# A change to a kernel

A Trainium2 kernel in raw Bass. Each change is traced through the code before it is run; then its result is given, and at the end why.

## The inputs

From the reference program:

~~~python
D_MODEL = 1024
BATCH = 1
SEQ = 512
DEPTH = 1
N_META = 16
EPS = 1e-6
ATT_HEADS = 8
ATT_HEAD_DIM = 64
ATT_WIDTH = ATT_HEADS * ATT_HEAD_DIM
Q_BLOCK = 128
HGRN_HEADS = 8
HGRN_K = 128
HGRN_V = 128
HGRN_KEY_WIDTH = HGRN_HEADS * HGRN_K
HGRN_WIDTH = HGRN_HEADS * HGRN_V
HGRN_CHUNK = 64
N_GROUPS = 4
EXPERTS_PER_GROUP = 8
N_EXPERTS = N_GROUPS * EXPERTS_PER_GROUP
TOP_K = 2
EXPERT_FF = 512
MOE_BLOCK = 128
IN_SIZES = (ATT_WIDTH, ATT_WIDTH, ATT_WIDTH, ATT_HEADS, HGRN_KEY_WIDTH, HGRN_KEY_WIDTH, HGRN_WIDTH, HGRN_WIDTH, D_MODEL, D_MODEL)
IN_WIDTH = sum(IN_SIZES)
D_FF = 2816
FOURIER_GROUPS = 8
FOURIER_GROUP_DIM = 64
D_FOURIER = FOURIER_GROUPS * FOURIER_GROUP_DIM
D_SCONV = 512
SCONV_WIDTH = 3
DN_HEADS = 4
DN_HEAD_DIM = 128
D_DN = DN_HEADS * DN_HEAD_DIM
DN_CONV_WIDTH = 3
CHUNK = 64
N_BRANCH = 3
PROJ_SIZES = (D_FOURIER, 3 * D_SCONV, 3 * D_DN, D_DN, 2 * DN_HEADS, 2 * DN_HEADS, N_BRANCH * D_MODEL)
_drawn_inputs = setup_inputs
def setup_inputs(seed=0):
    out = dict(first_inputs(seed))
    for name, value in second_inputs(seed + 1).items():
        if name != "x":
            out[name + "_2"] = value
    return out
def setup_inputs(seed=0):
    import zlib
    import numpy as np
    out = dict(_drawn_inputs(seed))
    spreads = {}
    factors = {'hgrn_norm_w': 3.416, 'b_router_group': 6.093, 'b_router_expert': 4.662, 'dn_norm_2': 3.91}
    for name, (base, spread) in spreads.items():
        noise = np.random.default_rng([zlib.crc32(name.encode()), seed]).standard_normal(out[name].shape)
        drawn = base * np.exp(spread * noise) if base else spread * noise
        out[name] = jnp.asarray(drawn.astype(out[name].dtype))
    for name, factor in factors.items():
        out[name] = (out[name] * factor).astype(out[name].dtype)
    return out
~~~

## The kernel

This version passes the check below. Parts that the changes do not touch are left out, as marked.

~~~python
from contextlib import ExitStack
import numpy as np
import concourse.bass as bass
from concourse import mybir
F32 = mybir.dt.float32
F32R = mybir.dt.float32r
I32 = mybir.dt.int32
U32 = mybir.dt.uint32
ALU = mybir.AluOpType
ACT = mybir.ActivationFunctionType
AX = mybir.AxisListType.X
MUL, ADD, SUB, MAX = ALU.mult, ALU.add, ALU.subtract, ALU.max
D, NM, S, L = 1024, 16, 512, 528
HF = 264
FF, NE, EFF = 2816, 32, 512
# ... lines 16 to 21 stand in the diff
SLOT = 2048
NSLOT = 4
BIG = 1e30
SETS = {"log": "natural_log_exp_and_others", "exp": "exp_and_others", "sigmoid": "sigmoid_and_others",
        "silu": "silu_and_others"}
HOLDS = {ACT.Ln: ("log",), ACT.Exp: ("log", "exp"), ACT.Tanh: ("exp", "sigmoid", "silu"), ACT.Sigmoid: ("sigmoid",),
         ACT.Silu: ("silu",)}
VECW = {"mix": 8, "lb": 16, "hn": 1, "ffn": 8, "fin": 8, "g": 48, "sc": 12, "dc": 36, "dn": 1, "fb": 1, "al": 8,
# ... lines 30 to 33 left out
    at, n = {}, 0
    for name, w in widths.items():
        at[name] = n
# ... lines 37 to 82 left out
class Sig:
    def __init__(self, sem, base, engine):
        self.sem, self.base, self.n, self.engine = sem, base, 0, engine
    def next(self):
        self.n += 1
        return self.sem
    def landing(self):
        self.n += 16
        return self.sem
    def at(self, n):
        return self.sem, self.base + n
    def last(self):
        return self.sem, self.base + self.n
class Signals:
    def __init__(self, nc):
        self.nc, self.idle, self.open, self.count = nc, {}, [], 0
    def take(self, engine, name):
        idle = self.idle.setdefault(engine, [])
        if idle:
            sem, base = idle.pop(0)
        else:
            self.count += 1
            sem, base = self.nc.alloc_semaphore(f"{engine}_{name}{self.count}"), 0
        s = Sig(sem, base, engine)
# ... lines 107 to 118 left out
    def pdma(self, name):
        return self.take("pdma", name)
    def close(self, kept=()):
        for s in self.open:
            if s not in kept:
                self.idle[s.engine].append((s.sem, s.base + s.n))
        self.open = list(kept)
class K:
    def __init__(self, nc, a, out):
        self.nc, self.a, self.out = nc, a, out
        self.P, self.V, self.A, self.G, self.SP = nc.tensor, nc.vector, nc.scalar, nc.gpsimd, nc.sync
        self.sig = Signals(nc)
        self.ps = nc.alloc_psum_tensor("ps", [128, 8, 512], F32).ap()
        self.until = [()] * 8
# ... lines 133 to 139 stand in the diff
        self.con_all, self.vec_all = con, vec
        self.con = {n: con[:, CON[n]:CON[n] + w] for n, w in CONW.items()}
        self.vec = {n: vec[:, VEC[n]:VEC[n] + w] for n, w in VECW.items()}
        self.ident = self.con["id"]
        self.wf, self.wr = sb("wf", [128, 8, 8]), sb("wr", [128, 8, 36])
        self.hT = sb("hT", [128, 8, L])
        self.uT, self.ul = self.both("uT", [128, 8, L])
# ... lines 147 to 149 left out
        self.vrow = nc.dram_tensor("vrow", [S, D], F32, kind="Internal").ap()
    def sb(self, name, shape, dt=F32):
        return self.nc.alloc_sbuf_tensor(name, shape, dt).ap()
    def both(self, name, shape, st=None):
        at = -(-self.nc.sbuf_base // 32) * 32
        x = st.enter_context(self.nc.sbuf_tensor(name, shape, F32)).ap() if st else self.sb(name, shape)
        return x, self.nc.alloc_sbuf_tensor_at(name + "r", shape, F32R, offset=at).ap()
    def at(self, name, shape, offset, dt=F32):
        return self.nc.alloc_sbuf_tensor_at(name, shape, dt, offset=offset).ap()
# ... lines 159 to 161 left out
        return self.P.matmul(out, lhsT, rhs, start=start, stop=stop, skip_group_check=True)
# ... lines 163 to 171 left out
    def take(self, *banks):
        for value in dict.fromkeys(v for b in banks for v in self.until[b]):
            self.P.wait_ge(*value)
# ... lines 175 to 184 left out
    def lend(self, more, rounded, *free, last=False):
        for i in range(more.shape[1]):
            self.slots.append((more[:, i, :], rounded[:, i, :]))
            sem, n = self.idle_landed.pop(0) if self.idle_landed else (
                self.nc.alloc_semaphore(f"weights{len(self.landed)}"), 0)
            self.landed.append(sem)
# ... lines 191 to 196 stand in the diff
        self.idle_landed += [(self.landed[s], self.landings[s]) for s in range(first, first + n)]
    def load(self, src, n, *readers_done):
        s = self.order.pop(0)
        self.order.append(s)
        for value in self.reuse[s]:
            self.SP.wait_ge(*value)
        self.SP.dma_start(self.slots[s][0][:, 0:n], src).then_inc(self.landed[s], 16)
        self.reuse[s] = readers_done
        self.landings[s] += 16
        self.places.append((self.slots[s], self.landed[s], self.landings[s]))
        self.loads += 1
    def chunk(self, i):
        return self.places[i][0][0]
    def rounded(self, i):
# ... lines 211 to 217 left out
def after(eng, *values):
    for sem, n in values:
        eng.wait_ge(sem, n)
# ... lines 221 to 245 left out
    ins = []
# ... lines 247 to 259 left out
class Norm:
# ... lines 261 to 263 left out
        sig = k.sig
# ... lines 265 to 302 left out
    def root_act(self, *values, sums=None):
        k, n = self.k, self.n
        src = k.wide(6) if n > 512 else k.ps[:, 6, 0:n]
# ... lines 306 to 309 left out
        k.A.activation(two(rb) if n > 512 else rb, src, ACT.Ln, bias=k.eps[:, 0:1], scale=1.0 / D).then_inc(
# ... lines 311 to 326 left out
class Entry:
    def __init__(self, k, r0, gains, y, hi, lo, ahead):
        self.k, self.r0, self.n, self.gains, self.W = k, r0, L - r0, gains, ahead
        self.y, self.hi, self.lo = y, hi, lo
        sig = k.sig
# ... lines 332 to 364 left out
    def root_act(self):
# ... lines 366 to 369 left out
        k.A.activation(two(rb) if n > 512 else rb, k.wide(6) if n > 512 else k.ps[:, 7, 0:n], ACT.Ln, bias=k.eps[:, 0:1],
                       scale=1.0 / D).then_inc(self.log.next(), 1)
        k.A.wait_ge(*self.log.at(1))
        k.A.activation(rb, rb, ACT.Exp, scale=-0.5).then_inc(self.root.next(), 1)
class Split:
    def __init__(self, k, name):
        self.k, self.place, self.size, self.before = k, [], [], {}
        self.cast, self.rest, self.used = k.sig.act("cast" + name), k.sig.dve("rest" + name), k.sig.pe("used" + name)
# ... lines 378 to 389 left out
    def cast_act(self, i):
        if i < len(self.place):
            self.k.A.wait_ge(*self.k.there(self.place[i]))
# ... lines 393 to 403 left out
        self.before[i] = j
# ... lines 405 to 411 left out
class Parts:
    def __init__(self, k, name):
        self.k, self.high, self.low = k, k.sig.act("high" + name), k.sig.dve("low" + name)
    def high_act(self, src, h, *values, scale=1.0):
        after(self.k.A, *values)
        (self.k.A.copy(h, src) if scale == 1.0 else self.k.A.mul(h, src, scale)).then_inc(self.high.next(), 1)
    def low_dve(self, src, h, l, i, *values, scale=1.0):
# ... lines 419 to 421 left out
        (V.tensor_tensor(l, src, h, SUB) if scale == 1.0 else V.scalar_tensor_tensor(
            out=l, in0=src, scalar=scale, in1=h, op0=MUL, op1=SUB)).then_inc(self.low.next(), 1)
def setup(k):
# ... lines 425 to 429 left out
    k.A.dma_start(k.vec_all, a["vec"]).then_inc(k.ld_vec.landing(), 16)
    for m in range(4):
        k.SP.dma_start(k.hT[:, 2 * m:2 * m + 2, :], a["hT"][:, 2 * m:2 * m + 2, :]).then_inc(k.ld_h[m].landing(), 16)
    k.A.dma_start(k.con_all, a["con"]).then_inc(k.ld_con.landing(), 16)
    k.A.dma_start(k.wf, a["w_f"]).then_inc(k.ld_wf.landing(), 16)
    k.A.dma_start(k.wr, a["w_r"]).then_inc(k.ld_wr.landing(), 16)
# ... lines 436 to 463 left out
class Attention:
    TODO = [(p, j, q) for p in range(4) for j in range(2) for q in range(4)]
    def __init__(self, k, st, norm, parts, oaT):
        self.ahead = None
        self.k, self.norm, self.parts, self.oaT = k, norm, parts, oaT
        sb = lambda name, shape: st.enter_context(k.nc.sbuf_tensor(name, shape, F32)).ap()
# ... lines 470 to 472 left out
        self.prob, self.probT = sb("P", [128, 3, L]), sb("PT", [128, 3, 5, 128])
        self.sm = sb("sm", [128, 3, 4])
        sig = k.sig
        self.forget = sig.pe("forget")
        self.score, self.turned, self.value = sig.pe("score"), sig.pe("turned"), sig.pe("value")
        self.gate_act, self.q_out, self.v_out = sig.act("gate"), sig.act("q"), sig.act("v")
        self.exp, self.turn_act, self.o_out = sig.act("exp"), sig.act("turn"), sig.act("o")
# ... lines 480 to 484 left out
        self.W = Split(k, "a")
# ... lines 486 to 494 left out
        k, P = self.k, self.k.P
# ... lines 496 to 514 left out
        k, W = self.k, self.W
# ... lines 516 to 529 left out
        P = k.P
# ... lines 531 to 537 left out
    def score_pe(self, n):
        k, P = self.k, self.k.P
# ... lines 540 to 550 left out
        k.mm(k.ps[:, b + 1, 0:128], k.ident, k.con["tri"], False, True).then_inc(self.score.next(), 1)
        k.give((b, b + 1), self.exp.at(n + 1))
    def turn_pe(self, n):
        k, P = self.k, self.k.P
# ... lines 555 to 561 left out
    def value_pe(self, n):
        k, P = self.k, self.k.P
# ... lines 564 to 573 left out
        ins.then_inc(self.value.next(), 1)
        if n % 8 == 7:
            k.give((6,), self.o_out.at(p + 1))
    def act(self):
# ... lines 578 to 588 left out
        for n in range(len(self.TODO) + 2):
            if n < len(self.TODO):
# ... lines 591 to 597 left out
                A.activation(self.prob[:, u, 0:nk], self.score_view(b, q), ACT.Exp, bias=self.sm[:, u, 0:1],
                             accum_out=self.sm[:, u, 1:2]).then_inc(self.exp.next(), 1)
# ... lines 600 to 604 left out
            if n >= 2 and (n - 2) % 8 == 7:
                p = (n - 2) // 8
                A.wait_ge(*self.value.at(n - 1))
# ... lines 608 to 612 left out
        W = self.W
# ... lines 614 to 627 left out
    def dve(self):
# ... lines 629 to 645 left out
        for n in range(len(self.TODO) + 1):
            if n < len(self.TODO):
# ... lines 648 to 653 left out
                if n >= 3:
                    V.wait_ge(*self.value.at(n - 2))
                V.tensor_reduce(self.sm[:, u, 0:1], self.score_view(self.bank["score", n], q), AX, MAX,
                                negate=True).then_inc(self.top.next(), 1)
                V.wait_ge(*self.exp.at(n + 1))
# ... lines 659 to 676 left out
    def pool(self):
        k, G = self.k, self.k.G
        G.wait_ge(*self.gate_dve.at(5))
        for p in range(4):
            if p >= 2:
                G.wait_ge(*self.value.at(8 * (p - 1)))
            G.dma_start(self.ka[64:65, p % 2], self.fx[2 * p:2 * p + 2, 2, :]).then_inc(self.c_row[p % 2].landing(), 16)
class Branch:
    def __init__(self, k, st, oaT):
        self.k, self.oaT = k, oaT
        self.gt = st.enter_context(k.nc.sbuf_tensor("gt", [128, 2, S], F32)).ap()
        sig = k.sig
# ... lines 689 to 693 left out
        self.W = W
# ... lines 695 to 698 left out
        k, P = self.k, self.k.P
# ... lines 700 to 752 left out
class Hgrn:
    def __init__(self, k, st, oh, branch, W, part, ahead):
        self.k, self.oh, self.branch, self.ahead = k, oh, branch, ahead
        sb = lambda name, shape: st.enter_context(k.nc.sbuf_tensor(name, shape, F32)).ap()
# ... lines 757 to 764 left out
        sig = k.sig
# ... lines 766 to 778 left out
        self.W, self.part = W, part
# ... lines 780 to 799 left out
        G = self.k.G
# ... lines 801 to 815 left out
        k, W = self.k, self.W
# ... lines 817 to 828 left out
        k, P = self.k, self.k.P
# ... lines 830 to 841 left out
        k, P, i = self.k, self.k.P, h % 2
# ... lines 843 to 867 left out
        k, P, i, i3 = self.k, self.k.P, h % 2, h % 3
# ... lines 869 to 1014 left out
        k, V, W, i = self.k, self.k.V, self.W, h % 2
# ... lines 1016 to 1040 left out
    def level_dve(self, h, n):
# ... lines 1042 to 1087 left out
        src = k.ps[:, self.bank["level", h, n], 0:256].rearrange("p (c n x) -> p c n x", c=4, n=nb)
# ... lines 1089 to 1114 left out
class MixOut:
    def __init__(self, k, st, oh, oh_at, gt, nrm, W):
        self.k, self.oh, self.oh_at, self.gt, self.nrm, self.W = k, oh, oh_at, gt, nrm, W
        sb = lambda n: st.enter_context(k.nc.sbuf_tensor(n, [128, 8, S], F32R)).ap()
        self.oH, self.oL = sb("moh"), sb("mol")
        self.po, self.pm = Parts(k, "mo"), Parts(k, "mm")
        sig = k.sig
# ... lines 1122 to 1147 left out
    def logits_pe(self, m):
        k, b = self.k, self.lg_bank
        for h in range(2):
            k.P.wait_ge(*self.gained.at(m + h + 1))
            k.mm(k.ps[64 * h:64 * h + 36, b, :], k.wr[:, m + h, :], self.oh[:, m + h, :], m == 0, m == 6).then_inc(
                self.logits.next(), 1)
    def gain_act(self, m):
        k = self.k
        k.A.wait_ge(*self.h_out.at(m + 1))
        k.A.activation(self.oh[:, m, :], k.hT[:, m, NM:L], ACT.Copy, scale=k.vec["ffn"][:, m:m + 1]).then_inc(
            self.gained.next(), 1)
    def act(self):
        k, A, W = self.k, self.k.A, self.W
# ... lines 1161 to 1181 left out
    def dve(self):
        k, V, W = self.k, self.k.V, self.W
# ... lines 1184 to 1199 left out
        for m in range(8):
# ... lines 1201 to 1204 left out
            V.tensor_tensor(k.hT[:, m, NM:L], self.oh[:, m, :], k.ps[:, self.bank[16 + m], :], ADD).then_inc(
# ... lines 1206 to 1209 left out
    def pool(self):
        k, G = self.k, self.k.G
        G.wait_ge(*self.po.low.at(8))
        G.dma_start(self.oh, k.spill1[:, :, NM:L]).then_inc(self.back.landing(), 16)
BESIDE = [(), (0,), (), (1,), (), (2,), (), (3,), (4, 5, 6), (7,)]
STEPS = [(0, 0), (3, 3), (2, 2), (3, 3), (2, 2), (3, 3), (2, 2), (3, 3), (3, 2), (1, 1)]
def block1(k):
    loads = [k.ld_vec, k.ld_con, k.ld_wf, k.ld_wr]
    with ExitStack() as st:
        k.high(st, "buh")
        oaT = st.enter_context(k.nc.sbuf_tensor("oaT", [128, 4, S], F32)).ap()
        with ExitStack() as st2:
# ... lines 1222 to 1235 left out
            k.sig.close(loads + W.sigs)
        oh_at = k.nc.sbuf_base
        oh = st.enter_context(k.nc.sbuf_tensor("oh", [128, 8, S], F32)).ap()
        with ExitStack() as st2:
            branch = Branch(k, st, oaT)
            W2 = Split(k, "m1")
            rec = Hgrn(k, st2, oh, branch, W, part, W2)
            k.spill1 = k.nc.dram_tensor("hspill1", [128, 8, L], F32, kind="Internal").ap()
            k.spilled = k.sig.pdma("spilled")
# ... lines 1245 to 1254 stand in the diff
            k.join(*rec.sigs, k.spilled)
            k.sig.close(loads + W2.sigs)
        norm = Norm(k, NM, True)
        mix = MixOut(k, st, oh, oh_at, branch.gt, norm, W2)
        mix.pe()
        mix.act()
        mix.dve()
        mix.pool()
        k.join(*mix.sigs)
        k.sig.close(loads + norm.sigs + [mix.gained, mix.logits, mix.lg_out])
    return mix, [s.last() for s in mix.sigs]
class Route:
    def __init__(self, k, st, mix, nxt):
        self.k, self.mix, self.norm, self.nxt = k, mix, mix.nrm, nxt
        sb = lambda name, shape, dt=F32: st.enter_context(k.nc.sbuf_tensor(name, shape, dt)).ap()
        self.lg, self.oh = sb("lg", [128, 4, 36]), sb("roh", [128, 2, 4, 32])
# ... lines 1271 to 1274 left out
        self.R, self.B, self.G = sb("rR", [128, 8, 64]), sb("rB", [128, 8, NBLK]), sb("rG", [128, 8, NBLK])
        self.tokens, self.pair, self.gates = sb("rtok", [64, NOV]), sb("rpair", [128, NE // 2]), sb("rgates", [128, NBLK])
        self.row, self.rt = sb("rrow", [128, S]), sb("rroot", [128, 4])
        self.idx, self.more, self.ov = sb("idx", [128, NE // 2], U32), sb("idxo", [64, NOV], U32), k.at("ov", [1, 1 + NOV], 229280, I32)
        self.ovf = sb("rovf", [1, NOV])
        self.lgT, self.ac = sb("lgT", [36, S]), sb("eact", [128, 2, 512])
        self.lgT2 = k.sq[0:36, 0, 0:S]
# ... lines 1282 to 1289 stand in the diff
        self.rank, self.pick = sig.pe("rank"), sig.pe("pick")
        self.lg_out, self.rooted = mix.lg_out, sig.act("rooted")
        self.gexp, self.vexp, self.rowed = (sig.act(n) for n in ("gexp", "vexp", "row"))
        self.biased, self.gdiff, self.vdiff, self.both = (sig.dve(n) for n in ("biased", "gdiff", "vdiff", "both"))
# ... lines 1294 to 1297 left out
        self.rows = [sig.pdma(f"rows{i}") for i in range(4)]
        self.cleared = sig.pool("cleared")
        self.bank = {}
    def pe(self):
        k, P = self.k, self.k.P
# ... lines 1303 to 1316 left out
        P.wait_ge(*self.both.at(1))
# ... lines 1318 to 1322 left out
        ins = k.mm(k.ps[:, b + 1, 0:32], k.ones, self.pre[:, 3, :], True, True)
# ... lines 1324 to 1339 left out
    def row_pe(self, i):
# ... lines 1341 to 1345 left out
        ins.then_inc(self.rturn.next(), 1)
        k.give((b, b + 1), self.rowed.at(2 * i + 2))
    def row_act(self, i):
        A, ps, b = self.k.A, self.k.ps, self.bank["row", i]
        A.wait_ge(*self.rturn.at(i + 1))
# ... lines 1351 to 1370 left out
    def pool(self):
        k, G = self.k, self.k.G
        G.dma_start(k.hT[:, :, 0:NM], k.a["m2T"]).then_inc(k.ld_m2.landing(), 16)
        for i in range(4):
            G.wait_ge(*self.rowed.at(2 * i + 2))
            G.dma_start(k.vrow[128 * i:128 * i + 128, :], self.sent[:, i, :]).then_inc(self.rows[i].landing(), 16)
        G.wait_ge(*self.rturn.at(4))
        G.memset(self.xg, 0.0).then_inc(self.cleared.next(), 1)
# ... lines 1379 to 1386 left out
    def dve(self):
        k, V, mix, iota = self.k, self.k.V, self.mix, self.k.con["io"]
# ... lines 1389 to 1392 left out
        for h, lgT in enumerate((self.lgT, self.lgT2)):
            V.wait_ge(*mix.logits.at(7 + h))
            p = slice(64 * h, 64 * h + 36)
            V.tensor_tensor(lgT, k.ps[p, mix.lg_bank, :], k.rb[p, 0:S], MUL).then_inc(self.lg_out.next(), 1)
        self.choose_dve()
        self.place_dve()
    def choose_dve(self):
        k, V, s = self.k, self.k.V, self.step
        lg, oh, ee, e2, down, iota = self.lg, self.oh, self.ee, self.e2, self.io, k.con["io"]
# ... lines 1402 to 1432 left out
        V.scalar_tensor_tensor(out=ee, in0=oh[:, 0], scalar=-BIG, in1=ee, op0=MUL, op1=ADD).then_inc(s.next(), 1)
# ... lines 1434 to 1448 left out
        V.tensor_tensor(e2, oh[:, 0], oh[:, 1], ADD).then_inc(self.both.next(), 1)
        V.wait_ge(*self.both.at(1))
# ... lines 1451 to 1462 left out
    def place_dve(self):
        k, V, s = self.k, self.k.V, self.step
        oh, iota, b = self.oh, k.con["io"], self.bank["rank"]
        f = lambda j: self.s[:, j, :]
        nob, end = self.nb[:, 1, :], self.nb[:, 2, :]
# ... lines 1468 to 1483 left out
        V.tensor_tensor_scan(end, k.ones[:, 0:32], nob, 0.0, MUL, ADD).then_inc(s.next(), 1)
# ... lines 1485 to 1487 left out
        V.tensor_tensor(nob, end, nob, SUB).then_inc(s.next(), 1)
# ... lines 1489 to 1500 left out
        V.scalar_tensor_tensor(out=f(11), in0=f(11), scalar=NE - 1.0, in1=f(7), op0=ADD, op1=SUB).then_inc(s.next(), 1)
# ... lines 1502 to 1516 left out
        V.tensor_scalar(self.idx, k.ps[:, b, 0:NE // 2], -1.0, float(S), MUL, ADD).then_inc(self.indexed.next(), 1)
        V.tensor_scalar(self.pair, k.ps[:, b, 0:NE // 2], -1.0, float(S), MUL, ADD).then_inc(self.given.next(), 1)
        V.wait_ge(*self.pick.at(2))
        over = k.ps[0:64, b + 1, NBLK:NBLK + NOV]
        V.tensor_scalar(self.more, over, -1.0, float(S), MUL, ADD).then_inc(self.given.next(), 1)
# ... lines 1522 to 1524 left out
        V.tensor_tensor(self.cmp, end[0:1].unsqueeze(1).to_broadcast([1, NOV, 32]),
# ... lines 1526 to 1529 left out
        V.tensor_scalar(self.ov[:, 1:1 + NOV], self.ovf, NE - 1.0, None, ALU.min).then_inc(self.blocks.next(), 1)
        V.tensor_copy(self.ov[:, 0:1], end[0:1, 31:32]).then_inc(self.blocks.next(), 1)
class Experts:
    def __init__(self, k, st, route, more, free, nxt, ahead):
        self.nxt, self.ahead = nxt, ahead
# ... lines 1535 to 1541 stand in the diff
        part = lambda x, j: x[:, 1024 * j:1024 * j + 1024]
# ... lines 1543 to 1549 stand in the diff
        self.prod, self.h_out, self.y_dve, self.low = sig.dve("eprod"), sig.dve("ehout"), sig.dve("ey"), sig.dve("eylow")
        self.ones, self.added, self.split = sig.dve("eones"), sig.dve("eadded"), sig.dve("esplit")
        self.sigs = [self.added, self.outof, self.silu]
    def chunk_in(self, e):
        return self.chunk0 + (6 * e - 2 if e else 0)
    def chunk_out(self, e):
        return self.chunk0 + (6 * e + 8 if e < NE - 1 else 6 * e + 4)
    def bank(self, what, e):
        if what == "to" and e >= 4 * NE - 8:
# ... lines 1559 to 1565 left out
        return range(4 * (e - 3), 4 * (e - 3) + 4) if e >= 3 else ()
    def early(self, e):
        return self.steps(e) if e < NE else self.steps(e)[:2]
    def late(self, e):
# ... lines 1570 to 1578 stand in the diff
                    k.load(k.a["w_eout"][e - 1, c], 2048, self.outof.at(2 * (e - 1) + c + 1))
        k.take_back(self.more)
    def pe(self):
        self.rows_pe(0)
        for e in range(NE + 1):
            if e < NE:
                self.product_pe("in", e, self.xT[:, e % 2], self.chunk_in(e), 4, self.x_out.at(e + 1), self.into,
# ... lines 1586 to 1588 left out
            if e + 1 < NE:
# ... lines 1590 to 1598 left out
    def to_pe(self, n):
        k, b, (q, m) = self.k, self.bank("to", n), divmod(n, 8)
        k.take(b)
        if m == 0:
            k.P.wait_ge(*self.low.at(q + 2 if q == NE // 2 - 1 else q + 1))
            k.P.wait_ge(*self.ones.at(q + 1))
        c = slice(128 * m, 128 * m + 128)
        k.mm(k.ps[:, b, :], self.yh[q % 2][:, c], self.to[:, q % 2, :], True, False)
        k.mm(k.ps[:, b, :], self.yl[q % 2][:, c], self.to[:, q % 2, :], False, True).then_inc(self.comb.next(), 1)
        k.give((b,), self.added.at(n + 1))
    def rows_pe(self, e):
# ... lines 1610 to 1618 stand in the diff
        k, b = self.k, self.bank(what, e)
        k.take(b)
        k.P.wait_ge(*ready)
        for c in range(n):
# ... lines 1623 to 1630 left out
        k.give((b,), *free)
# ... lines 1632 to 1640 left out
    def act(self):
        k, A = self.k, self.k.A
        self.rows_act(0)
        for e in range(NE + 1):
# ... lines 1645 to 1648 left out
            if e < NE:
                k.table(ACT.Silu)
                A.wait_ge(*self.into.at(4 * e + 4))
# ... lines 1652 to 1672 left out
    def rows_act(self, e):
        k, A = self.k, self.k.A
        A.wait_ge(*self.xturn.at(e + 1))
        if e >= 2:
            A.wait_ge(*self.into.at(4 * (e - 1)))
        A.copy(self.xT[:, e % 2].rearrange("p a c -> p (a c)"), k.ps[:, self.bank("x", e), :]).then_inc(
            self.x_out.next(), 1)
    def dve(self):
        k, V = self.k, self.k.V
        gates, pair = self.route.gates, self.route.pair
        for e in range(NE + 1):
# ... lines 1684 to 1701 left out
            elif e:
# ... lines 1703 to 1706 left out
                if p:
                    V.tensor_scalar(self.to[:, q % 2, :], self.route.row, pair[:, q:q + 1], None, ALU.is_equal).then_inc(
# ... lines 1709 to 1712 left out
    def last_dve(self, e):
# ... lines 1714 to 1723 left out
        else:
            V.tensor_scalar(self.to[:, q % 2, :], self.route.row, self.route.pair[:, q:q + 1], None, ALU.is_equal).then_inc(
# ... lines 1726 to 1731 left out
        V.wait_ge(*self.high.at(e - NE // 2 + 1))
# ... lines 1733 to 1737 left out
        k.V.wait_ge(*self.comb.at(n + 1))
        if n >= 8:
            k.V.wait_ge(*self.added.at(n - 7))
        k.V.tensor_tensor(h, h, k.ps[:, self.bank("to", n), :], ADD).then_inc(self.added.next(), 1)
# ... lines 1742 to 1759 stand in the diff
        sb = lambda name, shape, dt=F32: st.enter_context(k.nc.sbuf_tensor(name, shape, dt)).ap()
        self.wo, self.ix, self.xg = sb("ovw", [128, 4, SLOT]), sb("ovi", [64, 1], U32), sb("ovx", [64, D])
        self.xT, self.hb = sb("ovxT", [128, 8, 64]), sb("ovh", [64, 2, 512])
        self.hT, self.yb = sb("ovhT", [128, 4, 64]), sb("ovy", [64, D])
        self.tk, self.gt, self.to = sb("ovt", [64, 1]), sb("ovg", [64, 1]), sb("ovto", [64, S])
        sem = lambda n: Sig(k.nc.alloc_semaphore("over_" + n), 0, n)
        self.turned, self.into, self.outof = sem("turned"), sem("into"), sem("outof")
        self.picked, self.moved, self.gated, self.summed = sem("picked"), sem("moved"), sem("gated"), sem("summed")
        self.silu, self.got, self.spread = sem("silu"), sem("got"), sem("spread")
        self.there = [sem(f"weights{c}") for c in range(6)]
    def run(self, count, *before):
        k, nc = self.k, self.k.nc
        with nc.If(count > 0):
            k.join(*before)
            for s in before:
                k.SP.wait_ge(*s.last())
            with nc.Fori(0, NOV) as j:
                with nc.If(j < count):
# ... lines 1778 to 1784 left out
                    n = self.got.sem.num
                    nc.gpsimd.dma_reset(range(n, n + 1))
                    nc.gpsimd.sem_clear(self.got.sem)
                    for s in (self.turned, self.into, self.outof, self.picked, self.moved, self.gated, self.summed,
                              self.silu, self.spread, *self.there):
                        nc.sync.sem_clear(s.sem)
                    nc.all_engine_barrier()
    def sp(self, e):
        k, SP = self.k, self.k.SP
        for c in range(4):
            SP.dma_start(self.wo[:, c, :], k.a["w_ein"][bass.ds(e, 1), c].rearrange("a p m -> (a p) m")).then_inc(
                self.there[c].landing(), 16)
        for c in range(2):
            SP.wait_ge(*self.into.at(c + 1))
            SP.dma_start(self.wo[:, c, :], k.a["w_eout"][bass.ds(e, 1), c].rearrange("a p m -> (a p) m")).then_inc(
                self.there[4 + c].landing(), 16)
    def pool(self):
        k, G = self.k, self.k.G
        G.wait_ge(*self.picked.at(2))
        G.indirect_dma_start(out=self.xg, out_offset=None, in_=k.vrow,
                             in_offset=bass.IndirectOffsetOnAxis(ap=self.ix, axis=0), bounds_check=S - 1,
                             oob_is_err=False).then_inc(self.got.landing(), 16)
    def pe(self):
        k, P = self.k, self.k.P
        P.wait_ge(*self.got.at(16))
# ... lines 1810 to 1813 left out
        for c in range(4):
# ... lines 1815 to 1819 left out
            ins.then_inc(self.into.next(), 1)
# ... lines 1821 to 1836 left out
    def act(self):
        k, A = self.k, self.k.A
        A.wait_ge(*self.into.at(4))
        A.activation(self.hb[:, 0, :], k.ps[0:64, 1, :], ACT.Silu).then_inc(self.silu.next(), 1)
    def dve(self, j):
        k, V = self.k, self.k.V
        V.memset(self.xg, 0.0).then_inc(self.picked.next(), 1)
        V.tensor_copy(self.ix, self.idx[:, bass.ds(j, 1)]).then_inc(self.picked.next(), 1)
        V.tensor_copy(self.tk, self.route.tokens[:, bass.ds(j, 1)]).then_inc(self.picked.next(), 1)
        V.tensor_copy(self.gt, self.route.gates[0:64, bass.ds(j + NE, 1)]).then_inc(self.picked.next(), 1)
# ... lines 1847 to 1852 left out
        V.tensor_scalar(self.to, self.route.row[0:64], self.tk, None, ALU.is_equal).then_inc(self.moved.next(), 1)
# ... lines 1854 to 1863 left out
class BlockEnd:
    def __init__(self, k):
        self.k, sig = k, k.sig
# ... lines 1867 to 1899 left out
    def meta_act(self):
# ... lines 1901 to 1903 left out
        A.activation(rb, k.ps[:, 7, 0:NM], ACT.Ln, bias=k.eps[:, 0:1], scale=1.0 / D).then_inc(self.mlog.next(), 1)
        A.wait_ge(*self.mlog.at(1))
        A.activation(rb, rb, ACT.Exp, scale=-0.5).then_inc(self.mroot.next(), 1)
    def act(self, added, W):
# ... lines 1908 to 1911 left out
        for m in range(8):
            A.wait_ge(*added.at(4 * NE - 7 + m))
# ... lines 1914 to 1954 left out
        self.exp = exp
# ... lines 1956 to 1968 left out
    def root_act(self):
# ... lines 1970 to 1972 left out
        k.A.activation(rb, k.ps[:, 6, :], ACT.Ln, bias=k.eps2[:, 0:1], scale=1.0 / D).then_inc(self.log.next(), 1)
# ... lines 1974 to 1986 left out
    def late_act(self):
# ... lines 1988 to 1990 left out
        k.A.activation(r, k.ps[:, self.bank, :], ACT.Ln, bias=k.eps[:, 0:1], scale=1.0 / D).then_inc(self.rlog.next(), 1)
# ... lines 1992 to 1998 left out
def experts(k, mix, free, kept):
    W = Split(k, "f1")
    end = BlockEnd(k)
    with ExitStack() as st:
        route = Route(k, st, mix, end)
        end.constants_dve()
        route.pe()
        route.act()
# ... lines 2007 to 2013 stand in the diff
            exp.first_pool()
            for eng in (k.P, k.V, k.A, k.G, k.SP):
                eng.wait_ge(*route.blocks.last())
            count = k.nc.values_load(route.ov[0:1, 0:1], min_val=0, max_val=NOV - 1)
            exp.pe()
            exp.act()
            exp.dve()
            exp.pool()
        with ExitStack() as st2:
            Overflow(k, st2, route).run(count, *exp.sigs, *exp.got)
            k.set = None
    k.high(k.st, "uh")
    end.pe(exp)
    end.act(exp.added, W)
    end.dve(exp, W)
    k.sig.close(kept + end.sigs + W.sigs + [exp.comb])
    return end, W, [s.last() for s in exp.sigs]
# ... lines 2031 to 2033 left out
class Ffn:
# ... lines 2035 to 2038 left out
        sb = lambda n, shape, dt=F32: st.enter_context(k.nc.sbuf_tensor(n + name, shape, dt)).ap()
# ... lines 2040 to 2043 left out
        self.W = W
# ... lines 2045 to 2053 left out
    def place(self, g, j):
# ... lines 2055 to 2062 left out
        k, W = self.k, self.W
# ... lines 2064 to 2091 left out
        k, norm, W = self.k, self.norm, self.W
# ... lines 2093 to 2139 left out
        k, r0, W, nxt = self.k, self.r0, self.W, self.nxt
# ... lines 2141 to 2168 left out
    def dve(self):
        k, r0, V, W, y, nxt = self.k, self.r0, self.k.V, self.W, self.k.uT, self.nxt
        rb = self.row(k.rb[:, 0:L - r0])
        for g in range(3):
# ... lines 2173 to 2190 left out
            for m in range(8):
# ... lines 2192 to 2196 left out
                dst, src = self.row(y[:, m, r0:L]), self.acc(self.bank[i])
                if g == 0:
                    V.tensor_copy(dst, src).then_inc(self.y.next(), 1)
                else:
                    V.wait_ge(*self.y.at(8 * g - 7 + m))
                    V.tensor_tensor(dst, src, dst, ADD).then_inc(self.y.next(), 1)
# ... lines 2203 to 2224 left out
    def out_sp(self):
        k, SP = self.k, self.k.SP
        for m in range(8):
            SP.wait_ge(*self.added.at(m + 1))
            SP.dma_start(k.out[:, m, :], k.hT[:, m, NM:L]).then_inc(self.sent[m].landing(), 16)
def gain(k, j):
    return [k.vec["g"][:, 8 * j + i:8 * j + i + 1] for i in range(8)]
def ffn(k, name, r0, norm, W, g1, nxt, kept, free, ahead=None):
# ... lines 2233 to 2254 left out
class Decays:
    def __init__(self, k, st):
        self.k = k
        sb = lambda name, shape: st.enter_context(k.nc.sbuf_tensor(name, shape, F32)).ap()
# ... lines 2259 to 2262 left out
        sig = k.sig
# ... lines 2264 to 2270 left out
        k, P = self.k, self.k.P
# ... lines 2272 to 2281 left out
    def src(self):
        return self.k.ps[0:C2, self.bank["logit"], 0:96].rearrange("p (n c) -> p n c", n=NC2)
    def act1(self, W, i):
# ... lines 2285 to 2287 left out
        A.activation(self.be, self.src()[:, :, 0:8], ACT.Sigmoid).then_inc(self.beta.next(), 1)
# ... lines 2289 to 2314 left out
        k, P = self.k, self.k.P
# ... lines 2316 to 2339 left out
class ConvFourier:
    def __init__(self, k, st, norm, gains, sc, fo, dec):
        self.k, self.norm, self.gains, self.sc, self.fo, self.dec = k, norm, gains, sc, fo, dec
        sb = lambda name, shape: st.enter_context(k.nc.sbuf_tensor(name, shape, F32)).ap()
# ... lines 2344 to 2347 left out
        sig = k.sig
# ... lines 2349 to 2357 left out
        self.W, self.parts = norm.W, Parts(k, "u2")
        self.sigs = [self.sc_out, self.fo_out, self.parts.low, *dec.sigs]
        self.bank = {}
        order = [(j, x) for j in range(4) for x in (3, 0, 1, 2)]
# ... lines 2362 to 2371 left out
        k, W, norm = self.k, self.W, self.norm
# ... lines 2373 to 2383 left out
        k, P, W, dec = self.k, self.k.P, self.W, self.dec
# ... lines 2385 to 2419 left out
    def pool(self):
        k, G = self.k, self.k.G
        G.dma_start(self.dfs, k.a["dfs"]).then_inc(self.there_s.landing(), 16)
        for n in range(3):
            G.dma_start(self.dft[:, n].rearrange("p a c -> p (a c)"), k.a["dft"][n]).then_inc(self.there[n].landing(), 16)
    def act(self):
        k, A = self.k, self.k.A
        W = self.W
# ... lines 2428 to 2461 left out
        W = self.W
# ... lines 2463 to 2533 left out
class Gates:
    def __init__(self, k, st, sc, fo):
        self.k, self.sc, self.fo = k, sc, fo
        self.gt = st.enter_context(k.nc.sbuf_tensor("mgt", [128, 2, S], F32)).ap()
        self.gd = k.nc.dram_tensor("gspill", [128, 8, S], F32, kind="Internal").ap()
        sig = k.sig
# ... lines 2540 to 2544 left out
        self.W = W
# ... lines 2546 to 2551 left out
        k, W = self.k, self.W
# ... lines 2553 to 2579 left out
        yield from self.out_pe("S", m, tiles(kt(w[:, 512:1024], 4), 4), self.sc, NM, pair, self.s_mul.at(m + 1))
        yield from self.gate_pe("d", m, pair, self.sigm.at(3 * m + 3))
    def act(self, m):
        k, A, W, gt = self.k, self.k.A, self.W, self.gt
# ... lines 2584 to 2605 left out
        k, V, W, gt = self.k, self.k.V, self.W, self.gt
# ... lines 2607 to 2623 left out
        V.scalar_tensor_tensor(out=gt[:, 1, :], in0=gt[:, 1, :], scalar=1.0, in1=k.ps[:, self.bank["S", m], :], op0=ADD,
                               op1=MUL).then_inc(self.s_mul.next(), 1)
# ... lines 2626 to 2634 left out
        k, G = self.k, self.k.G
# ... lines 2636 to 2642 left out
class DeltaNet:
    def __init__(self, k, st, dn, dec, gates):
        self.k, self.dn, self.dec, self.gates = k, dn, dec, gates
        sb = lambda name, shape: st.enter_context(k.nc.sbuf_tensor(name, shape, F32)).ap()
# ... lines 2647 to 2649 left out
        self.of = sb("nof", [128, L])
# ... lines 2651 to 2661 left out
        sig = k.sig
        self.W = Split(k, "n")
# ... lines 2664 to 2721 left out
    def at(self, x, d, n):
        return x[:, d, C2 * n:C2 * n + C2]
    def row(self, b):
        return self.k.ps[0:C2, b:b + 2, 0:HF]
    def order(self, step, d):
# ... lines 2727 to 2732 left out
        k, P = self.k, self.k.P
# ... lines 2734 to 2752 left out
        k, W = self.k, self.W
# ... lines 2754 to 2784 left out
        k, P = self.k, self.k.P
# ... lines 2786 to 2807 left out
        k, P, dec = self.k, self.k.P, self.dec
# ... lines 2809 to 2833 left out
        k, P = self.k, self.k.P
# ... lines 2835 to 2862 left out
        k, P = self.k, self.k.P
# ... lines 2864 to 2878 left out
        k, P = self.k, self.k.P
        n = self.order(step, d)
        cols = slice(C2 * n, C2 * n + C2)
        last = step == NC2 - 1
# ... lines 2883 to 2911 left out
        k, P = self.k, self.k.P
# ... lines 2913 to 2972 left out
        k, A, W = self.k, self.k.A, self.W
# ... lines 2974 to 3120 left out
        W = self.W
# ... lines 3122 to 3204 left out
    def step_dve(self, h, step, d, fill):
# ... lines 3206 to 3216 left out
        S = self.Sd[:, d, :]
# ... lines 3218 to 3246 left out
        G, dec, i = self.k.G, self.dec, 2 * h + d
# ... lines 3248 to 3264 left out
        sig = k.sig
# ... lines 3266 to 3269 left out
        self.W = Split(k, "m2")
# ... lines 3271 to 3283 left out
        G = self.k.G
# ... lines 3285 to 3287 left out
        k, G = self.k, self.k.G
# ... lines 3289 to 3291 left out
        k, P, heads = self.k, self.k.P, self.net.dn_out
        last = self.net.bank["osum", 3]
# ... lines 3294 to 3316 left out
        k, A, W, y = self.k, self.k.A, self.W, self.gb
# ... lines 3318 to 3339 left out
        k, V, W, y = self.k, self.k.V, self.W, self.gb
# ... lines 3341 to 3384 left out
def mixer(k, norm, nxt, kept):
    with ExitStack() as st:
        sb = lambda name, n: st.enter_context(k.nc.sbuf_tensor(name, [128, 4, n], F32)).ap()
# ... lines 3388 to 3410 left out
        end = MixerEnd(k, st, dn, gates, net, gain(k, 3), nxt)
        end.first_pool(net)
        free = [s.last() for s in net.sigs + [gates.sent, k.spilled]]
# ... lines 3414 to 3454 left out
    at = lambda j, t: w[:, :, s[j] + 128 * t:s[j] + 128 * t + 128]
# ... lines 3456 to 3482 left out
    at = lambda j, m: w[:, :, s2[j] + 128 * m:s2[j] + 128 * m + 128]
# ... lines 3484 to 3495 left out
def program(nc, a, out):
# ... lines 3497 to 3499 left out
    mix, free = block1(k)
    with ExitStack() as k.st:
        norm, W, free = experts(k, mix, free, kept)
# ... lines 3503 to 3508 left out
        last, free = mixer(k, mixed, second, kept)
# ... lines 3510 to 3524 left out
~~~

## The check

Each version is built for the chip and then run in the instruction-level simulator with its race detector on. The run must end, and the outputs must be finite and agree with the reference within bounds. A version can fail by a data race, a semaphore race, a deadlock, NaN or inf, wrong values, a read of memory that it has not written, or a refusal by the build. The simulator fills memory that was never written with NaN and refuses most reads of bytes that still belong to an earlier tile. The race detector takes semaphore waits and drains, with what follows from them, as order. Queue order serves between TensorE's matmuls and transposes, except in the row-tile case below; on another engine it does not order a compute instruction's write after an earlier compute instruction's read, whatever the distance. It also counts as data races, when nothing orders them, two engines on one PSUM bank and 32-partition quadrant, reads included; two matmuls from different row tiles of one tiling mode into one bank and quadrant; and two Pool instructions in which different Q7 cores both read or both write the same 16 partitions, the cores being counted from each operand's start partition. A wait on an engine's compute instruction covers its earlier compute instructions. Most reads of SBUF or PSUM bytes last written under another tensor's name are refused, padding included.

## Change 1, to the kernel above

~~~diff
--- before.py
+++ after.py
@@ -16,6 +16,7 @@
 CAP = 64
 NOV = 16
 NBLK = NE + NOV
+EARLY = 5
 C2, NC2 = 88, 6
 LF, FOLD = L // 2 + 1, ((0, 88), (88, 176), (176, 265))
 EPS = 1e-6
@@ -133,7 +134,7 @@
         self.set = None
         self.turn = 0
         self.slots, self.landed, self.landings, self.reuse, self.order = [], [], [], [], []
-        self.places, self.loads, self.idle_landed = [], 0, []
+        self.places, self.loads, self.idle_landed, self.sent_early = [], 0, [], []
         self.lend(*self.both("ring", [128, NSLOT, SLOT]))
         sb = self.sb
         con, vec = sb("con", [128, NCON]), sb("vec", [128, NVEC])
@@ -191,6 +192,22 @@
             self.landings.append(n)
             self.reuse.append(free)
             self.order.insert(len(self.order) if last else i, len(self.slots) - 1)
+    def early(self, more, rounded, src, *free):
+        for value in free:
+            self.SP.wait_ge(*value)
+        sem, n = self.idle_landed.pop(0) if self.idle_landed else (
+            self.nc.alloc_semaphore(f"early{len(self.sent_early)}"), 0)
+        self.SP.dma_start(more, src).then_inc(sem, 16)
+        self.sent_early.append(((more, rounded), sem, n + 16))
+    def adopt(self, *readers_done):
+        place = self.sent_early.pop(0)
+        self.places.append(place)
+        self.loads += 1
+        self.slots.append(place[0])
+        self.landed.append(place[1])
+        self.landings.append(place[2])
+        self.reuse.append(readers_done)
+        self.order.append(len(self.slots) - 1)
     def take_back(self, n):
         first = len(self.slots) - n
         self.order = [s for s in self.order if s < first]
@@ -1245,10 +1262,15 @@
             k.G.dma_start(k.spill1, k.hT).then_inc(k.spilled.landing(), 16)
             rec.pool()
             rec.sp()
+            ahead, rounded = k.at("eahead", [128, EARLY, SLOT], 182464), k.at("eaheadr", [128, EARLY, SLOT], 182464, F32R)
             for w, n in (("w_oh", 8), ("w_o", 4)):
                 for m in range(n):
                     for x in range(2):
                         W2.load(k.a[w][m, :, 1024 * x:1024 * x + 1024])
+                    i = m - 3
+                    if w == "w_oh" and 0 <= i < EARLY:
+                        k.early(ahead[:, i, :], rounded[:, i, :], k.a["w_ein"][i // 4, i % 4],
+                                W2.used.at(1))
             rec.pe()
             rec.act()
             rec.dve()
@@ -1282,8 +1304,7 @@
         self.cmp = self.lgT[0:1, 0:32 * NOV].rearrange("p (n e) -> p n e", n=NOV)
         self.xT, self.hT = sb("exT", [128, 2, 8, 64]), sb("ehT", [128, 2, 4, 64])
         sb("rpad", [128, (mix.oh_at - k.nc.sbuf_base) // 4])
-        self.raw, self.xg = mix.oh, sb("xg", [128, 3, D])
-        sb("rpad2", [128, D])
+        self.raw, self.xg = mix.oh, sb("xg", [128, 2, D])
         self.sent = k.uT.rearrange("p a c -> p (a c)")[:, 0:4 * D].rearrange("p (i d) -> p i d", i=4)
         sig = k.sig
         self.lturn, self.rturn, self.tturn = sig.pe("lturn"), sig.pe("rturn"), sig.pe("rootturn")
@@ -1535,7 +1556,9 @@
         self.k, self.route, self.xg, self.idx = k, route, route.xg, route.idx
         sb = lambda name, shape, dt=F32: st.enter_context(k.nc.sbuf_tensor(name, shape, dt)).ap()
         self.more = more
-        k.lend(*k.both("rmore", [128, more, SLOT], st), *free)
+        both = k.both("rmore", [128, more, SLOT], st)
+        k.lend(*(x[:, 1:more - EARLY, :] for x in both), *free)
+        k.lend(*(x[:, 0:1, :] for x in both), route.rturn.at(4), last=True)
         self.xT, self.hT, self.ac = route.xT, route.hT, route.ac
         self.to = sb("eto", [128, 2, S], F32R)
         y, r = (x.rearrange("p a c -> p (a c)") for x in (k.uT, k.ul))
@@ -1543,7 +1566,7 @@
         self.yb, self.yl, self.yh = [part(y, j) for j in (0, 1)], [part(r, j) for j in (0, 1)], [part(r, j) for j in (2, 3)]
         self.chunk0 = k.loads
         sig = k.sig
-        self.got = [sig.pdma(f"got{i}") for i in range(3)]
+        self.got = [sig.pdma(f"got{i}") for i in range(2)]
         self.xturn, self.hturn, self.into, self.outof = sig.pe("xturn"), sig.pe("hturn"), sig.pe("into"), sig.pe("outof")
         self.comb = sig.pe("ecomb")
         self.x_out, self.silu, self.y_act, self.high = sig.act("exout"), sig.act("silu"), sig.act("ey"), sig.act("eyhigh")
@@ -1570,9 +1593,13 @@
         return () if e < NE else self.steps(e)[2:]
     def sp(self):
         k = self.k
+        for i in range(EARLY):
+            k.adopt(self.into.at(i + 1))
         for e in range(NE + 1):
             if e < NE:
                 for c in range(4):
+                    if 4 * e + c < EARLY:
+                        continue
                     k.load(k.a["w_ein"][e, c], 2048, self.into.at(4 * e + c + 1))
             if e:
                 for c in range(2):
@@ -1610,9 +1637,9 @@
         k, b = self.k, self.bank("x", e)
         k.take(b)
         q, p = e // 2, slice(64 * (e % 2), 64 * (e % 2) + 64)
-        k.P.wait_ge(*self.got[q % 3].at(16 * (q // 3 + 1)))
+        k.P.wait_ge(*self.got[q % 2].at(16 * (q // 2 + 1)))
         for x in range(8):
-            ins = k.P.transpose(k.ps[:, b, 64 * x:64 * x + 64], self.xg[p, q % 3, 128 * x:128 * x + 128], k.ident[p, p])
+            ins = k.P.transpose(k.ps[:, b, 64 * x:64 * x + 64], self.xg[p, q % 2, 128 * x:128 * x + 128], k.ident[p, p])
         ins.then_inc(self.xturn.next(), 1)
         k.give((b,), self.x_out.at(e + 1))
     def product_pe(self, what, e, x, chunk, n, ready, used, *free):
@@ -1742,18 +1769,18 @@
     def first_pool(self):
         self.k.G.wait_ge(*self.route.cleared.at(1))
         self.k.G.wait_ge(*self.route.indexed.at(1))
-        for q in range(3):
+        for q in range(2):
             self.gather_pool(q)
     def pool(self):
         k, G = self.k, self.k.G
-        for q in range(3, NE // 2):
-            G.wait_ge(*self.xturn.at(2 * (q - 3) + 2))
+        for q in range(2, NE // 2):
+            G.wait_ge(*self.xturn.at(2 * (q - 2) + 2))
             self.gather_pool(q)
     def gather_pool(self, q):
         k = self.k
-        k.G.indirect_dma_start(out=self.xg[:, q % 3, :], out_offset=None, in_=k.vrow,
+        k.G.indirect_dma_start(out=self.xg[:, q % 2, :], out_offset=None, in_=k.vrow,
                                in_offset=bass.IndirectOffsetOnAxis(ap=self.idx[:, q:q + 1], axis=0),
-                               bounds_check=S - 1, oob_is_err=False).then_inc(self.got[q % 3].landing(), 16)
+                               bounds_check=S - 1, oob_is_err=False).then_inc(self.got[q % 2].landing(), 16)
 class Overflow:
     def __init__(self, k, st, route):
         self.k, self.route, self.idx, self.ov = k, route, route.more, route.ov
@@ -2007,7 +2034,7 @@
         route.dve()
         route.pool()
         with ExitStack() as st2:
-            exp = Experts(k, st2, route, 10, free, end, W)
+            exp = Experts(k, st2, route, 11, free, end, W)
             k.join(*route.rows)
             exp.sp()
             first_parts(k, W, "w_fi1")
~~~

### Trace

1. Hunks in order.
   - `EARLY = 5`, and `sent_early` is added beside `idle_landed`.
   - `early` issues an SP DMA on its own semaphore. `adopt` turns that place into a ring slot.
   - In block1, tensors `eahead`/`eaheadr` at 182464 take five DMAs of `w_ein`, interleaved with the `w_oh` loads behind `W2.used.at(1)`.
   - In Route, `xg` goes from 3 to 2 rows and `rpad2` is gone.
   - In Experts, `more` goes from 10 to 11. Slots 1..5 are lent on `free`, slot 0 on `route.rturn.at(4)`, and slots 6..10 are left to the early places.
   - `got` goes from 3 to 2, with `q % 2` in `rows_pe` and `gather_pool`, and 2 in place of 3 in `first_pool` and `pool`.
   - `sp` adopts five places and skips their loads.

2. Geometry. Does the fixed address meet the lent slots? One slot is 2048*4 = 8192 bytes. `rpad` brings the stack to `mix.oh_at`, so `xg` lies on the first bytes of `oh`, which is 8*512*4 = 16384 bytes. Before, `xg` took 12288 and `rpad2` 4096, so `rmore` began at oh_at+16384 and ended at oh_at+98304. After, `xg` takes 8192, `rmore` begins at oh_at+8192, and 11*8192 = 90112 ends it at oh_at+98304. The end is unchanged, so `eto` and everything above it stay where they were. Slots 6..10 begin at oh_at+8192+49152 = oh_at+57344. For 182464 to match, oh_at must be 125120; the lines fixing oh_at are left out.

3. Cross-check from MixOut. With oh_at = 125120, `oh` ends at 141504 and `gt` (4096) at 145600. `moh` and `mol` (16384 each) end at 178368, leaving 4096 bytes below 182464 for anything in the omitted MixOut lines. The early region ends at 182464+40960 = 223424, `eto` adds 4096 to reach 227520, and `ov` sits at 229280. These figures fit together exactly, and 133312 is a multiple of 32, so `both` adds no rounding. No printed line contradicts the address.

4. Are Hgrn's bytes at 182464 and above free when the early DMA writes? SP executes `wait_ge(W2.used.at(1))` first. `used` is a PE signal of the `w_oh` product. Hgrn receives W2 as `ahead`, but the product itself belongs to `mix.pe()`, queued behind `k.join(*rec.sigs, k.spilled)`. A PE increment after that join carries the end of rec's signals with it. The body of `join` and Hgrn's use of W2 are left out, but the printed order supports this reading.

5. Does the new SP wait deadlock? Before it, m = 0..3 calls 8 loads. With four base ring slots, the fifth load already waits for a reader of an earlier chunk. `used.at(1)` concerns the first chunk, whose load is ahead on the queue. PE reaches it after rec, whose own loads come from `rec.sp()` or earlier. The later early calls repeat a wait already met. No cycle appears.

6. Chunk numbering. `early` touches neither `places` nor `loads`, so W2's place indices stay right, and `chunk0 = k.loads` is read before `adopt`. The adopted places are chunks 0..4, with sources (i//4, i%4) = (0,0..3),(1,0). `chunk_in(0)` is 0..3 and `chunk_in(1)` = 6-2 = 4..7: chunk 4 is adopted and 5, 6, 7 are loaded with c = 1..3. `chunk_out(0)` = 8, 9 follows, then `chunk_in(2)` = 10. `continue` skips only 4e+c < 5. The middle and last trips keep the old formulas.

7. Slots and readers. Range `1:more-EARLY` is 1:6, five slots at the front of `order`. Slot 0 goes to the end, and the adopted five follow it. Loads then run: five new slots (chunks 5..9), four ring slots (10..13), slot 0 (chunk 14), then adopted slots. An adopted slot's `reuse` is `(into.at(i+1),)`, the product that read chunk i, and the following `load` waits for it. `take_back(11)` removes 5+1+5 = 11. The counts close.

8. Landing values. `early` records n+16 and increments once. `adopt` puts n+16 in `landings`, so the next load targets n+32. That increment comes after PE waited for n+16, through the into signal. Five early transfers use five semaphores, which avoids the Trainium skill's warning on its DMA page that in-flight DMAs sharing a semaphore can satisfy each other's wait. An idle semaphore, if taken, comes from finished weights at its final count. Names `early0`..`early4` differ. Recycling does not repeat a `weights` name: it is numbered by `len(self.landed)`, which only grows.

9. Slot 0 bytes: oh_at+8192..+16384, the second half of `mix.oh`, called `raw`. Its readers include `logits_pe` and `row_pe`. Slot 0 waits only for `rturn.at(4)`. That increment is on the last transpose of the fourth row step. Matmuls complete in program order per the Trainium skill's TensorE page, so earlier logits reads are covered. The ACT writer `gain_act` is waited for by `logits_pe` through `gained`. The DVE reads of `oh` in `hT` precede `gain_act` through `h_out`. The POOL fill of `oh` precedes those. Nothing unordered is visible. Nor can the wait block: Route's rows need no later SP load in the printed lines.

10. Slots 1..5 cover 141504..182464, where `gt`, `moh` and `mol` stood. They keep `free`, the last values of `mix.sigs`. The early region lies above them, so the five transfers can overlap mix without touching it.

11. `xg` with two rows. Gather q writes row q%2 after `xturn.at(2*(q-2)+2)`. For q = 2 that is 2, both experts of pair 0 transposed; for q = 15 it is 28, pair 13. PE waits `got[q%2]` at 16*(q//2+1): q = 0 gives 16, q = 2 gives 32, q = 15 gives 128 on `got[1]`, its eighth transfer. The memset now covers exactly both rows before either gather, after `rturn.at(4)`, and `first_pool` waits `cleared`. Rows skipped out of bounds hold zeros or earlier finite rows, as with three buffers. The Overflow join takes `*exp.got`, now two signals.

12. Written names. Chunks 0..4 are written through `eahead` and handed on through the same pair, also for later loads; `rmore` never writes slots 6..10. `eaheadr` has the same shape and offset as `eahead`, the relation `both` makes for `rmore`/`rmorer`. Operands are SBUF for DMA and TensorE, legal for both.

13. Weighing. Ring indices, counts and the end of the allocation agree. The riskiest new access is the early DMA into 182464..223424 while block1 is still alive. It is closed by `W2.used.at(1)` behind the rec join and by MixOut's top staying below it. What remains open is omitted code only, so the forecast is a pass.

Verdict before the run: it passes the check (chance of passing: 79 in 100).

### Result

The version passed the check. It also gave the right result on a Trainium2 chip.

## Why change 1 passed

A near version failed with a data race:

~~~text
RaceCondition: Single-core race (core 0)
WRITE(rmore) without proper synchronization with prior op WRITE(oh) which is Activation instruction #407, but this WRITE is only synchronized with Activation instructions through #406. The current op is SDMA packets on HWDGE queue of SP (qSPDynamicHW) engines 0,1,2,3,4,5,6,7,8,9,10,11,12,13,14,15 (#93 on engine 0).
Prior Instruction I-6460 : ACT Activation wait:S[dve_top30]>=48 out=[dt.float32@oh_set+3584:[[4096, 128], [1, 512]]] in=[dt.float32@hT_set+3712:[[4224, 128], [1, 512]], 0, dt.float32@vec_set+32:[[191, 128], [1, 1]], 0] func=ActivationFunctionType.Copy  update:S[act_v23]++1
[cut]
~~~

From that version to this one:

~~~diff
--- before.py
+++ after.py
@@ -1557,5 +1557,7 @@
         sb = lambda name, shape, dt=F32: st.enter_context(k.nc.sbuf_tensor(name, shape, dt)).ap()
         self.more = more
-        k.lend(*(x[:, 0:more - EARLY, :] for x in k.both("rmore", [128, more, SLOT], st)), *free)
+        both = k.both("rmore", [128, more, SLOT], st)
+        k.lend(*(x[:, 1:more - EARLY, :] for x in both), *free)
+        k.lend(*(x[:, 0:1, :] for x in both), route.rturn.at(4), last=True)
         self.xT, self.hT, self.ac = route.xT, route.hT, route.ac
         self.to = sb("eto", [128, 2, S], F32R)
~~~

The tightest place is slot 0 of `rmore`. With `xg` cut to two rows (8192 bytes), `rmore` starts 8192 bytes into `mix.oh`, so slot 0 covers its rows m = 4..7. Row 7 is written by `gain_act(7)`.

The near version lent that slot on `*free` alone. Its message names `WRITE(rmore)` against ACT #407, which writes `oh_set+3584`. Since 3584 = 7*512, that is row 7, with `func=Copy`. The SP wait reached only ACT #406, one instruction short.

Here slot 0 is lent separately, on `route.rturn.at(4)`. PE increments `rturn` for the fourth row step only after `logits_pe`, which for m = 6, h = 1 executes `wait_ge(*self.gained.at(m + h + 1))`, that is `gained.at(8)`. The DMA is therefore ordered after the eighth gain, and after PE's reads of `raw`. The rule is the checker's: a wait on an engine's compute instruction covers its earlier compute instructions, and what follows from waits counts.

`last=True` puts the slot behind the others. Slots 1..5 start at the end of `oh`, so they touch none of its rows and keep `free`.

The trace in hindsight. The forecast was right. Step 9 decided it: it places slot 0 on the second half of `mix.oh` and closes the ACT write through `gained`, `logits_pe` and `rturn.at(4)`, the path the near version lacked. It does not say that `free` alone would fall short.



Steps 2 and 3 derive oh_at = 125120 from the fixed address, since the lines fixing it are left out. Step 4 rests on the unprinted body of `join` and on Hgrn's use of W2. The pass settles that the build accepts the names, that the early writes meet no race, and that the W2 wait does not deadlock; it does not confirm the number 125120.

To carry over. When a smaller buffer moves a DMA ring slot onto another tensor's bytes, list that tensor's last writer as well as its readers, and follow the slot's own wait to that exact instruction; a general list of finished signals may stop one instruction short.
